# Joined SBUF data buffer with the last residual in a freed x slot, half-group loads on paired semaphores, a new load/store order and rebalanced start-up casts

A Trainium2 kernel in Tile, reviewed for correctness before it was run.

## The reference

~~~python
import numpy as np
def setup_inputs():
    batch, m, k, n = 16, 512, 1024, 768
    return {
        "x": np.random.randn(batch, m, k).astype(np.float32),
        "weight": np.random.randn(k, n).astype(np.float32),
        "bias": np.random.randn(n).astype(np.float32),
        "residual": np.random.randn(batch, m, n).astype(np.float32),
    }
def reference(x: np.ndarray, weight: np.ndarray, bias: np.ndarray,
              residual: np.ndarray) -> np.ndarray:
    return (np.matmul(x, weight) + bias + residual).astype(np.float32)
import numpy as _np_drawn
_drawn = setup_inputs
def setup_inputs():
    _np_drawn.random.seed(127224572)
    return _drawn()
~~~

## The kernel before

This version passed the check below.

~~~python
from contextlib import ExitStack
import concourse.bass as bass
import concourse.tile as tile
from concourse import mybir
from concourse._compat import with_exitstack
FP32 = mybir.dt.float32
BF16 = mybir.dt.bfloat16
U32 = mybir.dt.uint32
P = 128
Q = 32
G = 8
B = 4
ORDER = ("x0a w0 w1 bias x0b r0a x1a r0b x1b r1 x2 r2 x3 r3 x4 st0 st1 r4 x5 r5 x6 st2 x7 "
         "r6 st3 st4 r7 st5 st6 st7a st7b st7c").split()
PARTS = {"": (0, 8), "a": (0, 4), "b": (4, 8)}
LAST_PARTS = {"a": (0, 4), "b": (4, 6), "c": (6, 8)}
@with_exitstack
def kernel_body(
    ctx: ExitStack,
    tc: tile.TileContext,
    x: bass.AP,
    weight: bass.AP,
    bias: bass.AP,
    residual: bass.AP,
    out: bass.AP,
):
    nc = tc.nc
    with tc.tile_critical(name="all", no_gpsimd_drain=True), ExitStack() as es:
        emit(nc, es, x, weight, bias, residual, out)
def emit(nc, es, x, weight, bias, residual, out):
    x2d = x.flatten_outer_dims()
    res2d = residual.flatten_outer_dims()
    out2d = out.flatten_outer_dims()
    M, K = x2d.shape
    N = weight.shape[1]
    R = K // P
    KQ = K // 4
    n_sub = M // P
    n_grp = n_sub // G
    n_bat = n_sub // B
    chunks = [(0, 512), (512, N - 512)]
    sp, act, dve, pool, pe = nc.sync, nc.scalar, nc.vector, nc.gpsimd, nc.tensor
    def sbuf(name, shape, dtype):
        return es.enter_context(nc.sbuf_tensor(name, shape, dtype))
    x_sb = sbuf("x_sb", [P, 2, G * K], FP32)
    ring = sbuf("ring", [P, 4, G, N], FP32)
    w_sb = sbuf("w_sb", [P, R, N], BF16)
    bias_rows = sbuf("bias_rows", [P, N], FP32)
    bias_bc = sbuf("bias_bc", [P, N], FP32)
    xb = sbuf("xb", [P, 4, B, R // 2, Q, 2], BF16)
    tq = sbuf("tq", [P, 2, B, R // 2, Q], U32)
    xt = sbuf("xt", [P, 2, B, R // 2, P], U32)
    po = es.enter_context(nc.psum_tensor("po", [P, 4, 1024], FP32))
    sems = {}
    def sem(name):
        if name not in sems:
            sems[name] = es.enter_context(nc.semaphore(name))
        return sems[name]
    def wait(eng, name, value):
        eng.wait_ge(sem(name), value)
    class Rising:
        def __init__(self, eng, name, first, step):
            self.eng, self.name, self.step = eng, name, step
            self.reg = eng.alloc_register(f"r_{name}")
            eng.reg_mov(self.reg, first)
        def wait(self):
            self.eng.wait_ge(sem(self.name), self.reg)
            self.eng.reg_add(self.reg, self.reg, self.step)
    class Fixed:
        def __init__(self, eng, name, first, step):
            self.eng, self.name, self.next, self.step = eng, name, first, step
        def wait(self):
            if self.next > 0:
                self.eng.wait_ge(sem(self.name), self.next)
            self.next += self.step
    EV0 = 2
    def group(ap, g):
        return ap[g * G * P:(g + 1) * G * P, :].rearrange("(p j) k -> p j k", p=P)
    def x_tile(s):
        sl = x_sb[:, s] if isinstance(s, int) else x_sb[:, bass.ds(s, 1)].rearrange("p o k -> p (o k)")
        return sl.rearrange("p (j k) -> p j k", k=K)
    def r_tile(s):
        return ring[:, s] if isinstance(s, int) else ring[:, bass.ds(s, 1)].rearrange(
            "p o j n -> p (o j) n")
    w_stage = ring[:, 3].rearrange("p j n -> p (j n)").rearrange("p (r n) -> p r n", n=N)
    w_rows = weight.rearrange("(p r) n -> p r n", p=P)
    def x_quarter(s, half, q):
        return x_tile(s)[:, half * B:(half + 1) * B, q * KQ:(q + 1) * KQ].rearrange(
            "p t (a j r) -> p t j a r", j=R // 2, r=2)
    def xb_words(q):
        return xb[:, q].rearrange("p t j a r -> p (t j a r)").bitcast(U32).rearrange(
            "p (t j a) -> p t j a", t=B, j=R // 2)
    def cast_w(eng, k):
        copy = eng.copy if eng is act else eng.tensor_copy
        copy(out=w_sb[:, k, :], in_=w_stage[:, k, :]).then_inc(sem("wc"), 1)
    def cast_x(s, half, q):
        act.copy(out=xb[:, q], in_=x_quarter(s, half, q)).then_inc(sem("cast"), 1)
    def move_blocks(half, q):
        for m in range(P // Q):
            act.copy(out=xt[q * Q:(q + 1) * Q, half, :, :, m * Q:(m + 1) * Q],
                     in_=tq[m * Q:(m + 1) * Q, q]).then_inc(sem("mv"), 1)
    def act_batch(s, half, tm, tqs, pt):
        for q in range(4):
            if q >= 2:
                tm.wait()
            cast_x(s, half, q)
        for q in (0, 1):
            if q == 0:
                pt.wait()
            tqs.wait()
            move_blocks(half, q)
    act.addr_align(128, max_nops=0)
    wait(act, "x0a", 16)
    for q in (0, 2, 3):
        cast_x(0, 0, q)
    tm, tqs, pt = Fixed(act, "tm", 1, 1), Fixed(act, "tq", 1, 1), Fixed(act, "pt", -B, B)
    for q in (0, 1):
        tqs.wait()
        move_blocks(0, q)
    pt.wait()
    wait(act, "w0", 16)
    cast_w(act, 3)
    wait(act, "w1", 16)
    cast_w(act, 7)
    for b, name in ((1, "x0b"), (2, "x1a"), (3, "x1b")):
        wait(act, name, 16)
        act_batch(b // 2 % 2, b % 2, tm, tqs, pt)
    xs = Rising(act, "x", 16, 16)
    tm, tqs, pt = Rising(act, "tm", 7, 1), Rising(act, "tq", 9, 1), Rising(act, "pt", 3 * B, B)
    with act.Fori(2, n_grp) as g:
        xs.wait()
        for half in (0, 1):
            act_batch(g % 2, half, tm, tqs, pt)
    def transpose_blocks(q):
        dve.transpose(out=tq[:, q], in_=xb_words(q)).then_inc(sem("tq"), 1)
    def transpose_and_move(half, q):
        words = xb_words(q)
        for m in range(P // Q):
            ins = dve.transpose(out=xt[q * Q:(q + 1) * Q, half, :, :, m * Q:(m + 1) * Q],
                                in_=words[m * Q:(m + 1) * Q])
        ins.then_inc(sem("tm"), 1)
    def evacuate(s, j, n, pt):
        pt.wait()
        rt = r_tile(s)[:, j:j + n, :]
        dve.tensor_add(out=rt, in0=po[:, j % 4:j % 4 + n, :N], in1=rt).then_inc(sem("ev"), 1)
    dve.addr_align(128, max_nops=0)
    dve.memset(bias_rows[:], 0.0).then_inc(sem("ev"), EV0)
    wait(dve, "x0a", 16)
    dve.tensor_copy(out=xb[:, 1], in_=x_quarter(0, 0, 1)).then_inc(sem("vcast"), 1)
    cast, pt = Fixed(dve, "cast", 1, 1), Fixed(dve, "pt", 2, 2)
    cast.wait()
    transpose_blocks(0)
    wait(dve, "vcast", 1)
    transpose_blocks(1)
    for q in (2, 3):
        cast.wait()
        transpose_and_move(0, q)
    wait(dve, "w1", 16)
    for k in (4, 5, 6):
        cast_w(dve, k)
    wait(dve, "bias", 16)
    dve.stream_shuffle(out=bias_bc[:], in_=bias_rows[:], mask=[0] * 32).then_inc(sem("bb"), 1)
    for q in (0, 1):
        cast.wait()
        transpose_blocks(q)
    cast.wait()
    transpose_and_move(1, 2)
    wait(dve, "r0a", 16)
    evacuate(0, 0, 2, pt)
    cast.wait()
    transpose_and_move(1, 3)
    cast, pt, rs = Rising(dve, "cast", 8, 1), Rising(dve, "pt", 4, 2), Rising(dve, "r", 16, 16)
    with dve.Fori(1, n_grp) as g:
        for half in (0, 1):
            for q in (0, 1):
                cast.wait()
                transpose_blocks(q)
            evacuate((g + 3) % 4, 2 + 4 * half, 2, pt)
            cast.wait()
            transpose_and_move(half, 2)
            if half:
                dve.wait_ge(sem("r"), rs.reg)
            else:
                rs.wait()
            evacuate(g % 4 if half else (g + 3) % 4, 0 if half else 4, 2, pt)
            cast.wait()
            transpose_and_move(half, 3)
    pt = Fixed(dve, "pt", n_sub - 4, 2)
    last = (n_grp - 1) % 4
    evacuate(last, 2, 2, pt)
    evacuate(last, 4, 2, pt)
    wait(dve, "add", 29)
    pt = Fixed(dve, "pt", n_sub - 1, 1)
    evacuate(last, 6, 1, pt)
    evacuate(last, 7, 1, pt)
    ev_end = EV0 + n_sub // 2 + 1
    wait(pool, "w0", 16)
    for k in (0, 1, 2):
        cast_w(pool, k)
    wait(pool, "bb", 1)
    def add_bias(t):
        g, j = divmod(t, G)
        rt = r_tile(g % 4)[:, j:j + 2, :]
        pool.tensor_add(out=rt, in0=rt,
                        in1=bias_bc[:, None, :].to_broadcast((P, 2, N))).then_inc(sem("add"), 1)
    adds = 0
    added = {}
    for t in range(0, n_sub - 2, 2):
        wait(pool, "ev", EV0 + t // 2 + 1)
        add_bias(t)
        adds += 1
        added[t + 1] = adds
        if t == n_sub - G - 2:
            wait(pool, "r", 16 * n_grp)
            add_bias(n_sub - 2)
            adds += 1
            assert adds == 29
    stores = []
    r_loads = 0
    for name in ORDER:
        into = name
        if name == "bias":
            wait(sp, "ev", EV0)
            src, dst = bias[None, :].to_broadcast((P // Q, N)), bias_rows[0:P:Q, :]
        elif name[0] == "w":
            k0 = int(name[1]) * (R // 2)
            src, dst = w_rows[:, k0:k0 + R // 2, :], w_stage[:, k0:k0 + R // 2, :]
        elif name[0] == "x":
            g, (j0, j1) = int(name[1]), PARTS[name[2:]]
            if g > 1:
                into = "x"
                wait(sp, "cast", 8 * (g - 1) - 1)
            if g > 2:
                wait(sp, "x", 16 * (g - 2))
            src, dst = group(x2d, g)[:, j0:j1, :], x_tile(g % 2)[:, j0:j1, :]
        elif name[0] == "r":
            g, (j0, j1) = int(name[1]), PARTS[name[2:]]
            if name != "r0a":
                into = "r"
                if r_loads:
                    wait(sp, "r", 16 * r_loads)
                r_loads += 1
            if g == 3:
                wait(sp, "wc", R)
            elif g > 3:
                wait(sp, f"st{g - 4}", 16)
            src, dst = group(res2d, g)[:, j0:j1, :], r_tile(g % 4)[:, j0:j1, :]
        else:
            g = int(name[2])
            j0, j1 = (LAST_PARTS if g == n_grp - 1 else PARTS)[name[3:]]
            end = g * G + j1
            if end == n_sub:
                wait(sp, "ev", ev_end)
            else:
                wait(sp, "add", added[end - 1])
            src, dst = r_tile(g % 4)[:, j0:j1, :], group(out2d, g)[:, j0:j1, :]
            stores.append(name)
        sp.dma_start(out=dst, in_=src).then_inc(sem(into), 16)
    for name in stores:
        wait(sp, name, 16)
    wait(pe, "wc", R)
    mv, tm, ev = Rising(pe, "mv", 8, 8), Rising(pe, "tm", 2, 2), Rising(pe, "ev", 1, 1)
    with pe.Fori(0, n_bat) as b:
        mv.wait()
        tm.wait()
        for i in range(B):
            if i % 2 == 0:
                ev.wait()
            words = xt[:, bass.ds(b % 2, 1), i].rearrange("p o j m -> p (o j) m").bitcast(
                BF16).rearrange("p j (m r) -> p j r m", r=2)
            for k in range(R):
                lhsT = words[:, k // 2, k % 2, :]
                for c, (n0, nl) in enumerate(chunks):
                    dst, rhs = po[:, i, n0:n0 + nl], w_sb[:, k, n0:n0 + nl]
                    if c == 0:
                        ins = pe.matmul(dst, lhsT=lhsT, rhs=rhs, start=(k == 0), stop=(k == R - 1))
                    else:
                        ins = pe.add_instruction(mybir.InstMatmult(
                            name=nc.get_next_instruction_name(),
                            ins=[pe.lower_ap(rhs), pe.lower_ap(lhsT, for_matmul_weights=True)],
                            outs=[pe.lower_ap(dst)],
                            start_tensor_calc=(k == 0),
                            stop_tensor_calc=(k == R - 1),
                            tile_size=(P, P), tile_position=(0, 0), ldweights=False))
            ins.then_inc(sem("pt"), 1)
_INS = ['x', 'weight', 'bias', 'residual']
_OUTS = [((16, 512, 768), 'float32')]
def kernel(**inputs):
    import numpy as _np
    import concourse.bacc as _bacc
    import concourse.tile as _tile
    from concourse import mybir as _mybir
    from concourse.bass_utils import run_bass_kernel_spmd as _run
    nc = _bacc.Bacc("TRN2", target_bir_lowering=False, num_devices=1)
    arrays, args = {}, []
    for name in _INS:
        a = _np.ascontiguousarray(inputs[name])
        if a.dtype.kind in "iu":
            a = a.astype(_np.int64)
        arrays[f"in_{name}_dram"] = a
        args.append(nc.dram_tensor(f"in_{name}_dram", a.shape, _mybir.dt.from_np(a.dtype), kind="ExternalInput").ap())
    for i, (shape, dtype) in enumerate(_OUTS):
        dt = _mybir.dt.from_np(_np.dtype(dtype))
        args.append(nc.dram_tensor(f"out_{i}_dram", shape, dt, kind="ExternalOutput").ap())
    with _tile.TileContext(nc) as tc:
        kernel_body(tc, *args)
    r = _run(nc, [arrays], core_ids=[0])
    got = tuple(r.results[0][f"out_{i}_dram"] for i in range(len(_OUTS)))
    return got[0]
~~~

## The change

The x slots and the residual ring become one `data` tensor, so that the last residual group can load into x slot 0 once `x6` has been cast, without waiting for a store to free a ring slot. Groups 1 and 2 of x, and residual group 1, load in halves on `xa`/`xb` and `ra`/`rb`, which lets ACT's rolled loop start one group earlier. Whole-group loads signal the first semaphore by DMA, and SP raises the second to keep the counts uniform. Start-up casts are spread over ACT, DVE and Pool, and the order of loads and stores is retuned.

~~~diff
--- before.py
+++ after.py
@@ -9,10 +9,10 @@
 P = 128
 Q = 32
 G = 8
 B = 4
-ORDER = ("x0a w0 w1 bias x0b r0a x1a r0b x1b r1 x2 r2 x3 r3 x4 st0 st1 r4 x5 r5 x6 st2 x7 "
-         "r6 st3 st4 r7 st5 st6 st7a st7b st7c").split()
+ORDER = ("x0a w0 w1 bias x0b r0a x1a r0b x1b r1a x2a r1b x2b r2 x3 r3 st0 x4 r4 x5 st1 x6 r5 "
+         "st2 x7 r6 st3 r7 st4 st5 st6 st7a st7b st7c").split()
 PARTS = {"": (0, 8), "a": (0, 4), "b": (4, 8)}
 LAST_PARTS = {"a": (0, 4), "b": (4, 6), "c": (6, 8)}
 @with_exitstack
 def kernel_body(
@@ -41,10 +41,11 @@
     chunks = [(0, 512), (512, N - 512)]
     sp, act, dve, pool, pe = nc.sync, nc.scalar, nc.vector, nc.gpsimd, nc.tensor
     def sbuf(name, shape, dtype):
         return es.enter_context(nc.sbuf_tensor(name, shape, dtype))
-    x_sb = sbuf("x_sb", [P, 2, G * K], FP32)
-    ring = sbuf("ring", [P, 4, G, N], FP32)
+    R_SLOT, X_SLOT = G * N, G * K
+    X1, X0 = 4 * R_SLOT, 4 * R_SLOT + X_SLOT
+    data = sbuf("data", [P, X0 + X_SLOT], FP32)
     w_sb = sbuf("w_sb", [P, R, N], BF16)
     bias_rows = sbuf("bias_rows", [P, N], FP32)
     bias_bc = sbuf("bias_bc", [P, N], FP32)
     xb = sbuf("xb", [P, 4, B, R // 2, Q, 2], BF16)
@@ -75,18 +76,20 @@
             self.next += self.step
     EV0 = 2
     def group(ap, g):
         return ap[g * G * P:(g + 1) * G * P, :].rearrange("(p j) k -> p j k", p=P)
-    def x_tile(s):
-        sl = x_sb[:, s] if isinstance(s, int) else x_sb[:, bass.ds(s, 1)].rearrange("p o k -> p (o k)")
-        return sl.rearrange("p (j k) -> p j k", k=K)
-    def r_tile(s):
-        return ring[:, s] if isinstance(s, int) else ring[:, bass.ds(s, 1)].rearrange(
-            "p o j n -> p (o j) n")
-    w_stage = ring[:, 3].rearrange("p j n -> p (j n)").rearrange("p (r n) -> p r n", n=N)
+    def span(start, size):
+        return data[:, start:start + size] if isinstance(start, int) else data[:, bass.ds(start, size)]
+    def x_rows(s, j, n):
+        return span(X0 + s * (X1 - X0) + j * K, n * K).rearrange("p (j k) -> p j k", k=K)
+    def r_home(g):
+        return (g % 4) * R_SLOT + ((g + 1) // n_grp) * (X0 - 3 * R_SLOT)
+    def r_rows(home, j, n):
+        return span(home + j * N, n * N).rearrange("p (j n) -> p j n", n=N)
+    w_stage = span(3 * R_SLOT, R * N).rearrange("p (r n) -> p r n", n=N)
     w_rows = weight.rearrange("(p r) n -> p r n", p=P)
     def x_quarter(s, half, q):
-        return x_tile(s)[:, half * B:(half + 1) * B, q * KQ:(q + 1) * KQ].rearrange(
+        return x_rows(s, half * B, B)[:, :, q * KQ:(q + 1) * KQ].rearrange(
             "p t (a j r) -> p t j a r", j=R // 2, r=2)
     def xb_words(q):
         return xb[:, q].rearrange("p t j a r -> p (t j a r)").bitcast(U32).rearrange(
             "p (t j a) -> p t j a", t=B, j=R // 2)
@@ -110,27 +113,24 @@
             tqs.wait()
             move_blocks(half, q)
     act.addr_align(128, max_nops=0)
     wait(act, "x0a", 16)
-    for q in (0, 2, 3):
+    for q in (1, 2):
         cast_x(0, 0, q)
     tm, tqs, pt = Fixed(act, "tm", 1, 1), Fixed(act, "tq", 1, 1), Fixed(act, "pt", -B, B)
+    pt.wait()
     for q in (0, 1):
         tqs.wait()
         move_blocks(0, q)
-    pt.wait()
-    wait(act, "w0", 16)
-    cast_w(act, 3)
     wait(act, "w1", 16)
     cast_w(act, 7)
-    for b, name in ((1, "x0b"), (2, "x1a"), (3, "x1b")):
-        wait(act, name, 16)
-        act_batch(b // 2 % 2, b % 2, tm, tqs, pt)
-    xs = Rising(act, "x", 16, 16)
-    tm, tqs, pt = Rising(act, "tm", 7, 1), Rising(act, "tq", 9, 1), Rising(act, "pt", 3 * B, B)
-    with act.Fori(2, n_grp) as g:
-        xs.wait()
-        for half in (0, 1):
+    wait(act, "x0b", 16)
+    act_batch(0, 1, tm, tqs, pt)
+    xa, xo = Rising(act, "xa", 16, 16), Rising(act, "xb", 16, 16)
+    tm, tqs, pt = Rising(act, "tm", 3, 1), Rising(act, "tq", 5, 1), Rising(act, "pt", B, B)
+    with act.Fori(1, n_grp) as g:
+        for half, loaded in ((0, xa), (1, xo)):
+            loaded.wait()
             act_batch(g % 2, half, tm, tqs, pt)
     def transpose_blocks(q):
         dve.transpose(out=tq[:, q], in_=xb_words(q)).then_inc(sem("tq"), 1)
     def transpose_and_move(half, q):
@@ -138,70 +138,74 @@
         for m in range(P // Q):
             ins = dve.transpose(out=xt[q * Q:(q + 1) * Q, half, :, :, m * Q:(m + 1) * Q],
                                 in_=words[m * Q:(m + 1) * Q])
         ins.then_inc(sem("tm"), 1)
-    def evacuate(s, j, n, pt):
+    def evacuate(home, j, n, pt):
         pt.wait()
-        rt = r_tile(s)[:, j:j + n, :]
+        rt = r_rows(home, j, n)
         dve.tensor_add(out=rt, in0=po[:, j % 4:j % 4 + n, :N], in1=rt).then_inc(sem("ev"), 1)
     dve.addr_align(128, max_nops=0)
     dve.memset(bias_rows[:], 0.0).then_inc(sem("ev"), EV0)
     wait(dve, "x0a", 16)
-    dve.tensor_copy(out=xb[:, 1], in_=x_quarter(0, 0, 1)).then_inc(sem("vcast"), 1)
+    dve.tensor_copy(out=xb[:, 0], in_=x_quarter(0, 0, 0)).then_inc(sem("vcast"), 1)
     cast, pt = Fixed(dve, "cast", 1, 1), Fixed(dve, "pt", 2, 2)
+    wait(dve, "vcast", 1)
+    transpose_blocks(0)
     cast.wait()
-    transpose_blocks(0)
-    wait(dve, "vcast", 1)
     transpose_blocks(1)
-    for q in (2, 3):
-        cast.wait()
-        transpose_and_move(0, q)
+    cast.wait()
+    transpose_and_move(0, 2)
+    wait(dve, "pcast", 1)
+    transpose_and_move(0, 3)
     wait(dve, "w1", 16)
-    for k in (4, 5, 6):
-        cast_w(dve, k)
+    cast_w(dve, 6)
     wait(dve, "bias", 16)
     dve.stream_shuffle(out=bias_bc[:], in_=bias_rows[:], mask=[0] * 32).then_inc(sem("bb"), 1)
     for q in (0, 1):
         cast.wait()
         transpose_blocks(q)
-    cast.wait()
-    transpose_and_move(1, 2)
+    for q in (2, 3):
+        cast.wait()
+        transpose_and_move(1, q)
     wait(dve, "r0a", 16)
-    evacuate(0, 0, 2, pt)
-    cast.wait()
-    transpose_and_move(1, 3)
-    cast, pt, rs = Rising(dve, "cast", 8, 1), Rising(dve, "pt", 4, 2), Rising(dve, "r", 16, 16)
+    evacuate(r_home(0), 0, 2, pt)
+    cast, pt = Rising(dve, "cast", 7, 1), Rising(dve, "pt", 4, 2)
+    ra, ro = Rising(dve, "ra", 16, 16), Rising(dve, "rb", 16, 16)
     with dve.Fori(1, n_grp) as g:
+        before = ((g + 3) % 4) * R_SLOT
         for half in (0, 1):
             for q in (0, 1):
                 cast.wait()
                 transpose_blocks(q)
-            evacuate((g + 3) % 4, 2 + 4 * half, 2, pt)
-            cast.wait()
-            transpose_and_move(half, 2)
+            evacuate(before, 2 + 4 * half, 2, pt)
+            for q in (2, 3):
+                cast.wait()
+                transpose_and_move(half, q)
             if half:
-                dve.wait_ge(sem("r"), rs.reg)
+                ra.wait()
+                evacuate(r_home(g), 0, 2, pt)
             else:
-                rs.wait()
-            evacuate(g % 4 if half else (g + 3) % 4, 0 if half else 4, 2, pt)
-            cast.wait()
-            transpose_and_move(half, 3)
+                ro.wait()
+                evacuate(before, 4, 2, pt)
     pt = Fixed(dve, "pt", n_sub - 4, 2)
-    last = (n_grp - 1) % 4
+    last = r_home(n_grp - 1)
     evacuate(last, 2, 2, pt)
     evacuate(last, 4, 2, pt)
     wait(dve, "add", 29)
     pt = Fixed(dve, "pt", n_sub - 1, 1)
     evacuate(last, 6, 1, pt)
     evacuate(last, 7, 1, pt)
     ev_end = EV0 + n_sub // 2 + 1
-    wait(pool, "w0", 16)
-    for k in (0, 1, 2):
+    wait(pool, "x0a", 16)
+    pool.tensor_copy(out=xb[:, 3], in_=x_quarter(0, 0, 3)).then_inc(sem("pcast"), 1)
+    for k in range(6):
+        if k % 4 == 0:
+            wait(pool, f"w{k // 4}", 16)
         cast_w(pool, k)
     wait(pool, "bb", 1)
     def add_bias(t):
         g, j = divmod(t, G)
-        rt = r_tile(g % 4)[:, j:j + 2, :]
+        rt = r_rows(r_home(g), j, 2)
         pool.tensor_add(out=rt, in0=rt,
                         in1=bias_bc[:, None, :].to_broadcast((P, 2, N))).then_inc(sem("add"), 1)
     adds = 0
     added = {}
@@ -210,14 +214,21 @@
         add_bias(t)
         adds += 1
         added[t + 1] = adds
         if t == n_sub - G - 2:
-            wait(pool, "r", 16 * n_grp)
+            wait(pool, "ra", 16 * (n_grp - 1))
             add_bias(n_sub - 2)
             adds += 1
             assert adds == 29
     stores = []
-    r_loads = 0
+    landed = {}
+    def load_into(kind, g, part):
+        name = kind + (part or "a")
+        landed[name] = landed.get(name, 0) + 16
+        assert landed[name] == 16 * (g if (kind, part) != ("r", "b") else g + 1)
+        if landed[name] > 16:
+            wait(sp, name, landed[name] - 16)
+        return name
     for name in ORDER:
         into = name
         if name == "bias":
             wait(sp, "ev", EV0)
@@ -225,38 +236,45 @@
         elif name[0] == "w":
             k0 = int(name[1]) * (R // 2)
             src, dst = w_rows[:, k0:k0 + R // 2, :], w_stage[:, k0:k0 + R // 2, :]
         elif name[0] == "x":
-            g, (j0, j1) = int(name[1]), PARTS[name[2:]]
+            g, part = int(name[1]), name[2:]
+            j0, j1 = PARTS[part]
+            if g > 0:
+                into = load_into("x", g, part)
             if g > 1:
-                into = "x"
-                wait(sp, "cast", 8 * (g - 1) - 1)
-            if g > 2:
-                wait(sp, "x", 16 * (g - 2))
-            src, dst = group(x2d, g)[:, j0:j1, :], x_tile(g % 2)[:, j0:j1, :]
+                wait(sp, "cast", 4 * (2 * g - 3 - (part == "a")) + 2)
+            if name == "x2a":
+                wait(sp, "vcast", 1)
+                wait(sp, "pcast", 1)
+            src, dst = group(x2d, g)[:, j0:j1, :], x_rows(g % 2, j0, j1 - j0)
         elif name[0] == "r":
-            g, (j0, j1) = int(name[1]), PARTS[name[2:]]
+            g, part = int(name[1]), name[2:]
+            j0, j1 = PARTS[part]
             if name != "r0a":
-                into = "r"
-                if r_loads:
-                    wait(sp, "r", 16 * r_loads)
-                r_loads += 1
+                into = load_into("r", g, part)
             if g == 3:
                 wait(sp, "wc", R)
+            elif g == n_grp - 1:
+                wait(sp, "cast", 4 * (2 * g - 1) + 2)
             elif g > 3:
                 wait(sp, f"st{g - 4}", 16)
-            src, dst = group(res2d, g)[:, j0:j1, :], r_tile(g % 4)[:, j0:j1, :]
+            src, dst = group(res2d, g)[:, j0:j1, :], r_rows(r_home(g), j0, j1 - j0)
         else:
             g = int(name[2])
             j0, j1 = (LAST_PARTS if g == n_grp - 1 else PARTS)[name[3:]]
             end = g * G + j1
             if end == n_sub:
                 wait(sp, "ev", ev_end)
             else:
                 wait(sp, "add", added[end - 1])
-            src, dst = r_tile(g % 4)[:, j0:j1, :], group(out2d, g)[:, j0:j1, :]
+            src, dst = r_rows(r_home(g), j0, j1 - j0), group(out2d, g)[:, j0:j1, :]
             stores.append(name)
         sp.dma_start(out=dst, in_=src).then_inc(sem(into), 16)
+        if name[0] in "xr" and len(name) == 2:
+            other = name[0] + "b"
+            landed[other] = landed.get(other, 0) + 16
+            sp.sem_inc(sem(other), 16)
     for name in stores:
         wait(sp, name, 16)
     wait(pe, "wc", R)
     mv, tm, ev = Rising(pe, "mv", 8, 8), Rising(pe, "tm", 2, 2), Rising(pe, "ev", 1, 1)
~~~

## The check

The check is the build for the chip, then a run in the instruction-level simulator with its race detector on. The run must end, and the outputs must be finite and agree with the reference within bounds. The ways it can end:

A. it passes
B. a data race: two accesses to the same memory (SBUF, PSUM or DRAM) that nothing orders, a PSUM bank conflict among them
C. a semaphore race: a wait that different increments can meet, or an increment or clear that is not ordered with a wait and can change what the wait sees
D. deadlock or hang: instructions wait on each other for ever, whether the build finds the cycle, the simulator stops, or the run times out
E. NaN or inf turns up in an output or on the way
F. wrong values: finite, but they differ from the reference by more than the check allows
G. a read of memory that was never written or still holds another tile's data, or an access out of bounds
H. the build refuses the kernel: no space, an operand or instruction that the hardware rules do not allow, or a check of the builder such as low-precision accumulation
I. the chip stops the program with an error

## The review, before the run

**Layout and space.** `data` is 40960 fp32 per partition, the same bytes as the old `x_sb` plus `ring`. X1 starts at 24576 and X0 at 32768. `r_home(7)` is 18432 + 14336 = 32768, which is X0, and `r_home(3)` stays at 18432. The largest dynamic x span ends exactly at 40960. The register expressions now use `//` and a negative factor, which is a small build risk.

**Cast counts.** ACT makes 2 casts in batch 0 and 4 in each later batch, so batch b ends at 2 + 4b.
- `x2a` waits for 2, plus `vcast` and `pcast`.
- `x2b` waits for 6, `x3` for 14 and `x7` for 46.
- `r7` waits for 54, the end of `x6`'s casts.

Each of these frees the right rows.

**xb, tq, xt.** ACT's batch 1 overwrites `xb[:, 0]` and `xb[:, 1]` after `tq` 1 and 2, and `xb[:, 2]` and `xb[:, 3]` after `tm` 1 and 2. DVE reads Pool's quarter after `pcast`. The loop starts (`tm` 3, `tq` 5, ACT `pt` 4, `cast` 7, DVE `pt` 4) continue the prologue. DVE's writes to `xt` follow `pt` 4 and 8, so PE has finished the batch that used that half. Safe.

**PSUM, weights, tail.** PE's `ev` waits still pair with the evacuations. `wc` gets 6 from Pool, 1 from DVE and 1 from ACT, which is 8. `ev_end` is 35 = 2 + 31 + 2. Pool's `ra` wait is 112, which is `r7`, and 29 adds precede the last two evacuations. Safe.

**SP order.** Following each load's slot wait and each store's `add` wait shows no cycle. `x4` needs cast 22, which needs only loads already issued. `r4` follows `st0`, and `r7` needs no store.

**The `b` semaphores.** These deserve the least trust. Whole loads end with `sp.sem_inc(sem(other), 16)`. SP executes this right after issuing the DMA, not when any data lands. The wait in `load_into` guards only `name`, which for a whole load is `xa` or `ra`. Nothing makes SP wait for the last DMA on `xb` or `rb` before it adds 16 itself.

For `rb`, the order is `r0b`, `r1b`, then `r2`.
- `r1b` waits for `rb` >= 16, so it is ordered after `r0b`.
- Between issuing `r1b` and the `sem_inc` of `r2`, SP waits only for `xb` >= 16, `cast` >= 6 and `ra` >= 16. None implies that `r1b` has landed.
- `rb` can therefore reach 32 as `r0b` plus SP's 16. DVE's `ro.wait()` at g = 2 wants 32 to mean that `r1b` is in, and it then evacuates rows 4 and 5 of group 1.

For `xb`, the order is `x1b`, `x2b`, then `x3`.
- `x2b` waits for `xb` >= 16.
- `x3` waits for `xa` >= 32 (`x2a` landed) and `cast` >= 14 (group 1 cast), then issues its DMA and adds 16 to `xb`. Neither wait covers `x2b`.
- ACT's `loaded.wait()` for half 1 at g = 2 needs 32, which `x1b` plus SP's increment can supply while `x2b` is in flight. Four casts of stale rows could follow.

Sharing SP's queue does not help. The Trainium skill's page "DMA: Bandwidth & Descriptors" says that only the full completion count shows data has landed, and it warns that other increments on a shared semaphore can fill that count early.

From g = 3 on, the preceding `xa` or `ra` wait covers the whole group, so the early increment is harmless there. The unsafe step is the changeover from DMA increments to SP increments, once on each semaphore. The old code waited for the shared count before every new load on it, and that property is lost here.

The waits at 32 can be met by different, unordered increments, so a semaphore race is the likeliest first report. A data race on `data` is the other way the same fault could surface. If the DMAs happen to land first and the detector looks only at the observed order, the run would pass.

A 9%, B 14%, C 67%, D 2%, E 1%, F 2%, G 1%, H 4%, I 0%

Forecast: C.

## The result

The version failed with a semaphore race.

~~~text
SemaphoreRace: Activation (I-870) waits for semaphore $110 xb >= 32, which can be met by SP (I-356) (incremented it to 32) and also by SP (I-363) (incremented it to 48): on hardware the wait may pass after either.
~~~

## The repair

A later version passed the same check. Against the failing version:

~~~diff
--- before.py
+++ after.py
@@ -219,7 +219,7 @@
             add_bias(n_sub - 2)
             adds += 1
             assert adds == 29
-    stores = []
+    stores, whole = [], []
     landed = {}
     def load_into(kind, g, part):
         name = kind + (part or "a")
@@ -271,9 +271,15 @@
             stores.append(name)
         sp.dma_start(out=dst, in_=src).then_inc(sem(into), 16)
         if name[0] in "xr" and len(name) == 2:
-            other = name[0] + "b"
-            landed[other] = landed.get(other, 0) + 16
-            sp.sem_inc(sem(other), 16)
+            whole.append(name[0] + "b")
+        if name == "r3":
+            wait(sp, "rb", landed["rb"])
+            wait(sp, "xb", landed["xb"])
+        if name[0] in "xr" and int(name[1]) >= 3 and name != "x3":
+            for other in whole:
+                landed[other] += 16
+                sp.sem_inc(sem(other), 16)
+            whole.clear()
     for name in stores:
         wait(sp, name, 16)
     wait(pe, "wc", R)
~~~

## Which parts matter

Each of these was run through the same check:

- only the part of the repair at lines 222 to 222 (from `stores = []`) of the failing version: failed with a semaphore race, as before

## Why

The lines at fault are the last ones of the SP loop:

`if name[0] in "xr" and len(name) == 2:`
`sp.sem_inc(sem(other), 16)`

For a whole-group load, SP raises the `b` semaphore itself right after it issues the DMA. `load_into` waits only on the semaphore that the whole load's DMA raises, which is `xa` or `ra`. Nothing makes SP wait for the last DMA that raises `xb` or `rb`.

The increments of `xb` begin with the DMA of `x1b` and the DMA of `x2b`. Next comes the `sem_inc` after `x3`. `x2b` is ordered after `x1b`, because `load_into` emits a wait for `xb` >= 16 first. Before the `sem_inc` of `x3`, SP waits for `xa` >= 32 and `cast` >= 14. The first shows that `x2a` landed, the second that the casts of group 1 are done. Neither covers `x2b`.

The tool's numbers fit this. After the DMA of `x2b`, SP's code emits seven instructions:
- the wait for `ra` >= 16, the DMA of `r2`, and the `sem_inc` on `rb`;
- the wait for `xa` >= 32, the wait for `cast` >= 14, the DMA of `x3`, and the `sem_inc` on `xb`.

If I-356 is the DMA of `x2b`, the seventh is I-363. The tool prints no load names, so this identification rests on the count.

The waiter is ACT's `loaded.wait()` on `xo`. That register starts at 16 at g = 1 and steps by 16, so `xb` >= 32 belongs to half 1 of g = 2, where ACT is about to cast the rows of `x2b`. On that reading, in the simulated run `x2b` landed first and raised `xb` to 32, and SP raised it to 48. Nothing fixes that order. With `x1b` landed, SP's 16 alone also gives 32, so the wait does not prove that `x2b` is in.

The repair's second hunk removes this. Whole loads are only noted, with `whole.append(name[0] + "b")`. After `r3` is issued, SP runs `wait(sp, "xb", landed["xb"])`, which is 32 at that point and can come only from `x1b` and `x2b`. Only then does it add the postponed increments. Every SP increment of `xb` now follows the landing of `x2b`, so `xb` >= 32 can mean only that. This cures the fault rather than silencing the check. From group 3 on, half 0's `xa` wait covers the whole group, so increments issued ahead of the data do no harm.

`wait(sp, "rb", landed["rb"])` closes the twin case. There `r2`'s `sem_inc` could raise `rb` to 32 while `r1b` was in flight, and DVE's `ro.wait()` at g = 2 wants 32. The tool reported only `xb`. No run shows whether `rb` would have been reported next.

The hunk at line 222 only creates the list. Run alone, it failed with a semaphore race as before, since the early `sem_inc` was still there. The second hunk cannot run without it.

The postponement to `r3` is one way to place the wait. A smaller form is `wait(sp, other, landed[other])` right after `other = name[0] + "b"`, before the line that adds 16 to `landed[other]`, which needs no list (not run). After that line it would wait for SP's own increment and hang. The lines inside the second hunk were not run apart, so the evidence does not show whether the `xb` wait without the `rb` wait would pass.

## On a chip

It could do harm on a chip: if `x2b` is still in flight when SP has added its 16 and ACT reaches its wait, ACT can cast rows that have not landed, and group 2's products can come out wrong without an error. This rests on the code and on the Trainium skill's page "DMA: Bandwidth & Descriptors", which says that DMAs are not ordered by sharing a queue and reports stale reads on trn2 when other increments fill a shared count early. No chip run is shown, and in the simulated run `x2b` landed first by the count above.

## The review in hindsight

The review named the fault and the letter. The deciding step was to list, for each `b` semaphore, the increments in SP's order and to ask what SP had waited for before its own `sem_inc`: "`x3` waits for `xa` >= 32 (`x2a` landed) and `cast` >= 14 (group 1 cast), then issues its DMA and adds 16 to `xb`. Neither wait covers `x2b`." It also placed the waiter at half 1 of g = 2 with the value 32; the tool's message names ACT and the value 32.

Its bound on the damage holds too: from g = 3 on the `xa` or `ra` wait covers the whole group, which is why the repair can keep the later `sem_inc` calls as they are. It treated `rb` and `xb` alike; only `xb` appears in the report, and the repair guards both.

It left open that the run might pass if the DMAs landed first. If I-356 is the DMA of `x2b`, that load did land first, since I-356 took the count to 32, and the checker still objected.

## What to carry to other kernels

When an engine raises by hand a semaphore that DMAs also raise, check that it first waits for the full count of every DMA already issued on that semaphore. Issuing the DMAs earlier from the same queue does not order their completion before the engine's own increment. Where a count passes from one kind of increment to another, write out the increments around the changeover and ask of each wait value which sums can reach it. A simulated run in which the data lands first does not clear such a wait.
